# A change to a kernel

A Trainium2 kernel in raw Bass. Each change is traced through the code before it is run; then its result is given, and at the end why.

## The inputs

From the reference program:

~~~python
D_MODEL = 1024
BATCH = 1
SEQ = 256
DEPTH = 1
NSA_HEADS = 8
NSA_KV_GROUPS = 2
NSA_REP = NSA_HEADS // NSA_KV_GROUPS
NSA_DH = 64
CMP_LEN = 32
CMP_STRIDE = 16
CMP_HIDDEN = 256
SLC_BLOCK = 64
SLC_TOP_N = 16
WINDOW = 512
NSA_Q_CHUNK = 64
MLA_HEADS = 8
MLA_Q_RANK = 256
MLA_KV_RANK = 128
MLA_NOPE = 64
MLA_ROPE = 32
MLA_V = 64
MLA_Q_BLOCK = 128
ROPE_THETA = 10000.0
T5_BUCKETS = 32
T5_MAX_DIST = 128
PEER_HEADS = 8
PEER_N_KEYS = 128
PEER_N_EXPERTS = PEER_N_KEYS * PEER_N_KEYS
PEER_KEY_DIM = 128
PEER_TOPK = 16
PEER_TOKEN_CHUNK = 128
NORM_EPS = 1e-6
MASK_VALUE = -1e30
FORCE_BONUS = 1e4
NSA_Q_COLS = NSA_HEADS * NSA_DH
NSA_KV_COLS = 6 * NSA_KV_GROUPS * NSA_DH
NSA_GATE_COLS = 3 * NSA_HEADS
MERGE_GATE_COLS = 2 * D_MODEL
IN_SPLITS = (NSA_Q_COLS, NSA_KV_COLS, NSA_GATE_COLS, MLA_Q_RANK, MLA_KV_RANK, MLA_ROPE, MERGE_GATE_COLS)
IN_COLS = sum(IN_SPLITS)
kernel_name = "hybrid_nsa_mla_peer_layer"
~~~

The reference program's inputs, by name, type and shape:

~~~text
x: float32 [1, 256, 1024]
ln_mix_g: float32 [1, 1024]
w_in: float32 [1, 1024, 3768]
nsa_cmp_pos_k: float32 [1, 32, 64]
nsa_cmp_pos_v: float32 [1, 32, 64]
nsa_cmp_k_w1: float32 [1, 2048, 256]
nsa_cmp_k_w2: float32 [1, 256, 64]
nsa_cmp_v_w1: float32 [1, 2048, 256]
nsa_cmp_v_w2: float32 [1, 256, 64]
mla_q_norm_g: float32 [1, 256]
mla_kv_norm_g: float32 [1, 128]
mla_w_uq: float32 [1, 256, 768]
mla_w_ukv: float32 [1, 128, 1024]
w_branch_nsa: float32 [1, 512, 1024]
w_branch_mla: float32 [1, 512, 1024]
w_out: float32 [1, 1024, 1024]
ln_ffn_g: float32 [1, 1024]
peer_w_query: float32 [1, 1024, 1024]
peer_sub_keys: float32 [1, 8, 2, 128, 64]
peer_u: float32 [1, 16384, 1024]
peer_v: float32 [1, 16384, 1024]
t5_bias: float32 [32, 8]
ln_final_g: float32 [1024]
~~~

## The kernel

This version passes the check below. Parts that the changes do not touch are left out, as marked.

~~~python
import math
from contextlib import ExitStack
import numpy as np
import concourse.bass as bass
from concourse import mybir
P = 128
T = 256
NT = T // P
D = 1024
KT = D // P
H = 8
G = 2
R = H // G
DH = 64
CMP_LEN, CMP_STRIDE, CMP_HID = 32, 16, 256
NC = (T - CMP_LEN) // CMP_STRIDE + 1
NC0 = (P - CMP_LEN) // CMP_STRIDE + 1
LP = CMP_LEN // 2
Q_RANK, KV_RANK, NOPE, ROPE = 256, 128, 64, 32
QK = NOPE + ROPE
BUCKETS, MAX_DIST = 32, 128
NK = 128
TOPK = 16
EPS = 1e-6
MASKED = -1e30
Q_COLS = H * DH
REST = 3 * H + Q_RANK + KV_RANK + ROPE
# ... lines 28 to 33 left out
PART_A = CV0
CQ0, CKV0, KR0 = 3 * H, 3 * H + Q_RANK, 3 * H + Q_RANK + KV_RANK
DIST = T + P - 1
# ... lines 37 to 49 stand in the diff
    ctx = ExitStack()
    with ctx:
        def sb(name, shape, dt=fp32):
            return ctx.enter_context(nc.sbuf_tensor(name, shape, dt))
        def sem(name):
            return ctx.enter_context(nc.semaphore(name))
        def strided(base, dims):
            return bass.AP(base.tensor, base.offset, [base.ap[0], *dims])
        def bcast(ap, n):
            return ap.unsqueeze(len(ap.shape)).to_broadcast([*ap.shape, n])
# ... lines 60 to 66 stand in the diff
        area = early("area", [P, 8192])
        xnT = early("xnT", [P, KT * T])
# ... lines 69 to 77 stand in the diff
            v_ = base[:, offset:offset + n]
            if len(dims) == 2:
                return v_.rearrange("p (a b) -> p a b", b=dims[1])
# ... lines 81 to 86 stand in the diff
        def keep_(n):
            at[0] += n
            return part(keep, at[0] - n, n)
        win = part(big, 0, KT, PART_A)
        wb = part(big, 0, 2, 4, D)
        mgT = part(big, 8192, 2 * KT, T)
# ... lines 93 to 96 left out
        onat = [part(big, 19968 + s * 1024, NT, H * DH) for s in range(2)]
# ... lines 98 to 103 left out
        Vm = part(big, 28672, NT, H * DH)
        oT = part(big, 29696, 2 * 4, T)
        wcv = part(big, 29696, KT, 2 * P)
        blkT = part(big, 31744, 2, LP, G * NC)
        tmp = part(big, 31744, H * DH)
        w1 = part(area, 0, 2, LP, CMP_HID)
# ... lines 110 to 113 left out
        S = part(big, 24576, NT, 2 * H, NK)
# ... lines 115 to 127 left out
        yT = part(big, 0, KT, T)
        ynat = part(big, 2048, NT, D)
        sq_fin = part(big, 4096, D)
        gfin = part(big, 8192, D)
# ... lines 132 to 138 stand in the diff
        Vn = w_(NT, 2 * P)
        rest = w_(NT, REST)
        E = w_(2, 2, T)
        cT = part(work, at[0] - 2 * 2 * T, 3, T)
        hTk, hTv = w_(2, G * NC), w_(2, H * NC)
# ... lines 144 to 179 stand in the diff
        x_in, const_in, t5_in, bias_in, rev_out = (sem(n) for n in ("x_in", "const_in", "t5_in", "bias_in", "rev_out"))
        win_in = [sem(f"win_in{n}") for n in range(4)]
        merge_in = [sem(f"merge_in{n}") for n in range(2)]
# ... lines 183 to 189 stand in the diff
        dve_chain, act_chain = sem("dve_chain"), sem("act_chain")
        rev_ps, rev_sb = sem("rev_ps"), sem("rev_sb")
        ssq_ready, ms_ready, root_ready, xs_ready = (sem(n) for n in ("ssq_ready", "ms_ready", "root_ready", "xs_ready"))
        xT_ps, xnT_act, xnT_dve = sem("xT_ps"), sem("xnT_act"), sem("xnT_dve")
        job_done, job_act, job_dve = sem("job_done"), sem("job_act"), sem("job_dve")
        c_ssq, c_ms, c_root, cn_ready, kr_ready, rope_ready = (
            sem(n) for n in ("c_ssq", "c_ms", "c_root", "cn_ready", "kr_ready", "rope_ready"))
        hid_ps, hid_ready, kc_ps, kc_ready, vb_ready = (sem(n) for n in ("hid_ps", "hid_ready", "kc_ps", "kc_ready", "vb_ready"))
        L_done, L_free, max_ready, E_ready = (sem(n) for n in ("L_done", "L_free", "max_ready", "E_ready"))
# ... lines 199 to 204 stand in the diff
        br_done, br_free, merged_ready = sem("br_done"), sem("br_free"), sem("merged_ready")
        h_ps, h_ready = sem("h_ps"), sem("h_ready")
        qp_done, qp_ready, s_done, s_ready = (sem(n) for n in ("qp_done", "qp_ready", "s_done", "s_ready"))
        best_sub, best_exp, picks_ready, pT_done, pT_ready = (
            sem(n) for n in ("best_sub", "best_exp", "picks_ready", "pT_done", "pT_ready"))
# ... lines 210 to 216 stand in the diff
        J_QT = J_QN + 4
        J_MG = J_QT + 4
        JOBS = J_MG + 8
        DVE_JOBS = (J_CK, J_CV)
        UNITS = 2 + 3 * NT * H // 2
        def unit(n):
# ... lines 223 to 229 stand in the diff
            return sum(j in DVE_JOBS for j in range(n))
        def wait_job_evacuated(eng, n):
            if n in DVE_JOBS:
                eng.wait_ge(job_dve, dve_jobs_before(n) + 1)
            else:
                eng.wait_ge(job_act, act_jobs_before(n) + 1)
# ... lines 236 to 241 left out
        def _(sp):
# ... lines 243 to 247 left out
            sp.dma_start(w1[:, 0], w1k.rearrange("(k p) c -> p k c", p=P)).then_inc(w1_in, 16)
            sp.dma_start(w1[:, 1], w1v.rearrange("(k p) c -> p k c", p=P)).then_inc(w1_in, 16)
# ... lines 250 to 265 left out
            sp.wait_ge(job_done, JOBS)
            sp.dma_start(keysT, keys_t).then_inc(keys_in, 16)
            sp.wait_ge(oT_ps, 4)
            sp.dma_start(wq, w_query.rearrange("(k p) c -> p k c", p=P)).then_inc(wq_in, 16)
            sp.wait_ge(h_ps, 4)
            def load(src, slot, n):
                sp.dma_start(raw[:, slot * D:(slot + 1) * D], src[n]).then_inc(raw_in[slot], 16)
# ... lines 273 to 278 left out
            with sp.Fori(0, NK // RING) as it:
                for s in range(RING):
                    sp.wait_ge(lo_ready, (it * RING + s + NK - RING + 1) * 2)
                    load(v_t, s, it * RING + s)
            for i in range(NT):
                sp.wait_ge(out_ready, i + 1)
                sp.dma_start(out[i * P:(i + 1) * P, :], ynat[:, i]).then_inc(out_done, 16)
# ... lines 286 to 293 stand in the diff
            pool.wait_ge(rev_out, 16)
            pool.dma_start(biasM, bass.AP(rev_dram, P - 1, [[DIST - 1, P], [P * DIST, H], [1, T]])).then_inc(bias_in, 16)
            with pool.Fori(0, 2 * NK // RING) as it:
                for s in range(RING):
                    for f in range(2):
                        pool.wait_ge(hi_ready, (it * RING + s) * 2 + f + 1)
                        a, b = s * D + f * KH * P, s % 2 * D + f * KH * P
                        nc.gpsimd.tensor_tensor(lo[:, b:b + KH * P], raw[:, a:a + KH * P],
                                                as_f32(hi[:, b:b + KH * P]), ALU.subtract).then_inc(lo_ready, 1)
            pool.wait_ge(half_used, 4 * NK)
# ... lines 304 to 315 stand in the diff
                ins.then_inc(act_chain, 1)
                act.wait_ge(act_chain, chain[0])
            act.wait_ge(x_in, 16)
            for i in range(NT):
                link(nc.scalar.activation(xs[:, i], h3[:, i], ACT.Square, accum_out=ssq[:, i:i + 1]))
            nc.scalar.copy(rstd[:, 0:NT], ssq[:, 0:NT]).then_inc(ssq_ready, 1)
            act.wait_ge(ms_ready, 1)
            nc.scalar.activation(rstd[:, 0:NT], ssq[:, 0:NT], ACT.Sqrt).then_inc(root_ready, 1)
            def gained_transposes(first, gain, done):
                act.wait_ge(const_in, CONSTS * 16)
                for q in (0, 2):
                    act.wait_ge(xT_ps, first + q + 1)
                    for m in range(4):
                        k = q % 2 * 4 + m
                        last = nc.scalar.activation(xnT3[:, k, (q // 2) * P:(q // 2 + 1) * P],
                                                    ps[2 + q][:, m * P:(m + 1) * P], ACT.Copy,
                                                    scale=gain[:, k:k + 1])
# ... lines 333 to 339 stand in the diff
                act.wait_ge(job_done, n + 1)
                if n in (J_Q0, J_Q1):
                    last = nc.scalar.copy(qT[:, 2 * n:2 * n + 2], b[:, :].rearrange("p (a t) -> p a t", t=T))
                elif n == J_K:
# ... lines 344 to 359 left out
                elif n < J_QT:
                    i, half = divmod(n - J_QN, 2)
                    last = nc.scalar.copy(qn[:, i, half * 384:(half + 1) * 384], b[:, 0:384])
                elif n < J_MG:
                    i, quad = divmod(n - J_QT, 2)
                    last = nc.scalar.copy(mqT[0:QK, quad * 4:quad * 4 + 4, i * P:(i + 1) * P],
# ... lines 366 to 373 stand in the diff
                    for i in range(NT):
                        nc.scalar.activation(sq[:, 0:Q_RANK], rest[:, i, CQ0:CKV0], ACT.Square,
                                             accum_out=ssq[:, 2 + i:3 + i])
                        link(nc.scalar.activation(sq[:, Q_RANK:Q_RANK + KV_RANK], rest[:, i, CKV0:KR0], ACT.Square,
                                                  accum_out=ssq[:, 4 + i:5 + i]))
                    nc.scalar.copy(rstd[:, 2:6], ssq[:, 2:6]).then_inc(c_ssq, 1)
                if n == J_V:
                    act.wait_ge(c_ms, 1)
                    nc.scalar.activation(rstd[:, 2:6], ssq[:, 2:6], ACT.Sqrt).then_inc(c_root, 1)
            for n in range(J_KN):
# ... lines 384 to 403 stand in the diff
                    act.wait_ge(cmp_sub, n + 1)
                    ncv = NC0 if n == 0 else NC
                    e = Ec[:, n].rearrange("p (h c) -> p h c", c=NC)[:, :, 0:ncv]
                    nc.scalar.activation(e, e, ACT.Exp).then_inc(cmp_exp, 1)
                else:
                    br, i, pr = unit(n)
# ... lines 410 to 418 left out
                if n < 2:
                    nc.scalar.copy(eT[n % 2][0:H * NC, 0:P], ps[4 + n % 2][0:H * NC, 0:P]).then_inc(eT_ready, 1)
                else:
                    w = 2 * (i + 1) * P
                    nc.scalar.copy(eT[n % 2][:, 0:w], ps[4 + n % 2][:, 0:w]).then_inc(eT_ready, 1)
                for j in fill_jobs(n):
                    evacuate(j)
            for q in range(4):
# ... lines 427 to 432 stand in the diff
            nc.scalar.copy(rstd[:, 0:NT], ssq[:, 0:NT]).then_inc(ssq_ready, 1)
            act.wait_ge(ms_ready, 2)
            nc.scalar.activation(rstd[:, 0:NT], ssq[:, 0:NT], ACT.Sqrt).then_inc(root_ready, 1)
            gained_transposes(4, gffn, 2)
            for j in range(4):
                act.wait_ge(qp_done, j + 1)
                nc.scalar.copy(qpT[:, 2 * j:2 * j + 2], ps[j][:, :].rearrange("p (a t) -> p a t", t=T)).then_inc(qp_ready, 1)
            for q in range(2 * 4):
                i, f = divmod(q, 4)
                act.wait_ge(s_done, q + 1)
                nc.scalar.copy(S[:, i, 4 * f:4 * f + 4],
                               ps[(q + 4) % 8][:, :].rearrange("p (a t) -> p a t", t=NK)).then_inc(s_ready, 1)
            nc.scalar.copy(xh[:, :], xnT[:, :]).then_inc(xh_ready, 1)
            def split(c, slot, it, early_=False):
                act.wait_ge(raw_in[slot], (it + 1) * 16)
                for f in range(2):
# ... lines 449 to 451 left out
                    nc.scalar.copy(hi[:, b:b + KH * P], raw[:, a:a + KH * P]).then_inc(hi_ready, 1)
# ... lines 453 to 458 left out
            def split_w(c, s):
                nc.scalar.copy(wh[:, s % 2 * T:(s % 2 + 1) * T], big[:, ds(c * T, T)]).then_inc(wh_ready, 1)
            def v_stage(it, last_=False):
                for s in range(RING):
# ... lines 463 to 466 left out
                    act.wait_ge(half_used, c * 2 + (2 * NK + 2))
# ... lines 468 to 472 left out
            for i in range(NT):
                act.wait_ge(best_sub, i + 1)
                nc.scalar.activation(best[i], best[i], ACT.Exp).then_inc(best_exp, 1)
            with act.Fori(13, LOOPS) as it:
                u_stage(it)
            act.wait_ge(pT_done, 1)
# ... lines 479 to 486 stand in the diff
            split_w(0, 0)
            split_w(1, 1)
            with act.Fori(0, LOOPS - 1) as it:
                v_stage(it)
            for s in range(RING):
                c = (LOOPS - 1) * RING + s
                split(c + NK + 2, (s + 2) % RING, LOOPS - 1 + (s + 2) // RING + NK // RING)
                act.wait_ge(half_used, c * 2 + 2 * NK + 2)
# ... lines 495 to 500 left out
            act.wait_ge(half_used, 4 * NK)
# ... lines 502 to 513 left out
        def _(dve):
            chain = [0]
            vec = nc.vector
            def link(ins):
                chain[0] += 1
                ins.then_inc(dve_chain, 1)
                dve.wait_ge(dve_chain, chain[0])
            def self_wait(ins, sem_, count):
                ins.then_inc(sem_, 1)
                dve.wait_ge(sem_, count)
            def norm_scale(turn):
                dve.wait_ge(ssq_ready, turn + 1)
                vec.tensor_scalar(ssq[:, 0:NT], rstd[:, 0:NT], 1.0 / D, EPS, ALU.mult, ALU.add).then_inc(ms_ready, 1)
                dve.wait_ge(root_ready, turn + 1)
                link(vec.reciprocal(ssq[:, 0:NT], rstd[:, 0:NT]))
                for i in range(NT):
                    vec.tensor_scalar(xs[:, i], h3[:, i], ssq[:, i:i + 1], None, ALU.mult).then_inc(xs_ready, 1)
            def gained_transposes(first, gain):
                for q in (1, 3):
                    dve.wait_ge(xT_ps, first + q + 1)
                    for m in range(4):
                        k = q % 2 * 4 + m
                        last = vec.tensor_scalar(xnT3[:, k, (q // 2) * P:(q // 2 + 1) * P],
                                                 ps[2 + q][:, m * P:(m + 1) * P], gain[:, k:k + 1], None, ALU.mult)
                    last.then_inc(xnT_dve, 1)
            dve.wait_ge(x_in, 16)
            norm_scale(0)
# ... lines 541 to 547 stand in the diff
            vec.tensor_scalar(ssq[:, 4:6], rstd[:, 4:6], 1.0 / KV_RANK, EPS, ALU.mult, ALU.add).then_inc(c_ms, 1)
            for n, jb in enumerate(DVE_JOBS):
                dve.wait_ge(job_done, jb + 1)
                for par in range(2):
                    rows = slice(par * DH, (par + 1) * DH)
# ... lines 553 to 577 left out
            for i in range(NT):
                dve.wait_ge(job_act, act_jobs_before(J_QN + 2 * i + 1) + 1)
# ... lines 580 to 582 left out
                self_wait(last, rope_ready, i + 1)
            dve.wait_ge(kc_ready, 1)
            vec.tensor_tensor(VB[0:H * NC, :].rearrange("p (h d) -> p h d", d=DH), spread(vcs[0:H * NC, :], H),
# ... lines 586 to 610 stand in the diff
                k0 = CMP_LEN - 1 + (P if n == 0 else 0)
                dve.wait_ge(L_done, n + 1)
                self_wait(vec.scalar_tensor_tensor(
                    e, ps[2 + n][:, 0:H * 16].rearrange("p (h c) -> p h c", c=16)[:, :, 0:ncv], DH ** -0.5,
                    strided(biasM[:, 0, k0:k0 + 1], [[T, H], [CMP_STRIDE, ncv]]), ALU.mult, ALU.add), L_free, n + 1)
                link(vec.tensor_reduce(csum[:, n], e, AX.X, ALU.max))
                vec.tensor_tensor(e, e, bcast(csum[:, n], ncv), ALU.subtract).then_inc(cmp_sub, 1)
# ... lines 618 to 621 left out
            for n in range(2, UNITS):
                br, i, pr = unit(n)
# ... lines 624 to 627 left out
                scale = DH ** -0.5 if br < 2 else QK ** -0.5
                dve.wait_ge(L_done, n + 1)
                dve.wait_ge(T_done, n - 1)
                self_wait(vec.scalar_tensor_tensor(e, lg, scale, bias, ALU.mult, ALU.add), L_free, n + 1)
# ... lines 632 to 642 stand in the diff
                                            strided(mgT[:, c, 0:1], [[KT * T, 2], [1, T]]), ALU.mult), br_free, c + 1)
                self_wait(vec.tensor_tensor(mergedT[:, c], tmp[:, 0:T], tmp[:, T:2 * T], ALU.add), merged_ready, c + 1)
            for q in range(4):
# ... lines 646 to 648 left out
                last = vec.tensor_tensor(hh, hh, ps[q][:, :], ALU.add).then_inc(h_ready, 1)
# ... lines 650 to 652 left out
            dve.wait_ge(xh_ready, 1)
            vec.tensor_tensor(xl[:, :], xnT[:, :], as_f32(xh[:, :]), ALU.subtract).then_inc(xl_ready, 1)
            for i in range(NT):
# ... lines 656 to 674 left out
                vec.tensor_tensor(best[i], best[i], bcast(gsum, TOPK), ALU.subtract).then_inc(best_sub, 1)
# ... lines 676 to 686 left out
            for i in range(NT):
                dve.wait_ge(best_exp, i + 1)
                link(vec.tensor_reduce(gsum, best[i], AX.X, ALU.add))
                link(vec.reciprocal(gsum, gsum))
# ... lines 691 to 710 stand in the diff
                dve.wait_ge(g_done, n + (half * STEPS + 1))
                vec.tensor_tensor(w, ps[2 + s % 2][:, :].rearrange("p (t c) -> p t c", t=TB), w, ALU.mult).then_inc(w_done, 1)
            def rest_of_w(c, s):
                dve.wait_ge(wh_ready, c + 1)
                b = slice(s % 2 * T, (s % 2 + 1) * T)
                vec.tensor_tensor(wl[:, b], big[:, ds(c * T, T)], as_f32(wh[:, b]), ALU.subtract).then_inc(wl_ready, 1)
            dve.wait_ge(gelu_done, HALF)
# ... lines 718 to 728 left out
            dve.wait_ge(gelu_done, 2 * HALF)
# ... lines 730 to 747 left out
            dve.wait_ge(half_used, 4 * NK)
# ... lines 749 to 753 left out
            vec.tensor_scalar(ssq[:, 4:6], ssq[:, 4:6], 1.0 / D, EPS, ALU.mult, ALU.add).then_inc(f_ms, 1)
# ... lines 755 to 764 left out
        def _(pe):
            def mm(o, lhsT, rhs, start=True, stop=True, **kw):
# ... lines 767 to 773 stand in the diff
                for q in range(4):
                    i = q // 2
# ... lines 776 to 787 left out
            def job(n):
# ... lines 789 to 802 left out
                elif n in (J_CK, J_CV):
                    pe.wait_ge(win_in[2 + n - J_CK], 16)
                    src, lo = (win, CK0) if n == J_CK else (wcv, 0)
# ... lines 806 to 830 left out
                elif n < J_VM:
                    pe.wait_ge(wu_in, 32)
                    wait_job_evacuated(pe, J_CR)
                    for j in range(2):
                        hd = 2 * (n - J_KN) + j
# ... lines 836 to 840 left out
                elif n < J_QT:
                    i, half = divmod(n - J_QN, 2)
# ... lines 843 to 845 left out
                elif n < J_MG:
                    pe.wait_ge(rope_ready, NT)
                    i, quad = divmod(n - J_QT, 2)
                    for j in range(4):
                        hd = quad * 4 + j
# ... lines 851 to 857 left out
            for n in range(J_KN):
                job(n)
# ... lines 860 to 879 stand in the diff
                if n >= 2:
                    pe.wait_ge(L_free, n - 1)
                b = ps[2 + n % 2]
                if n < 2:
                    for hd in range(H):
                        g, r = divmod(hd, R)
                        rows = slice(g * DH, (g + 1) * DH)
# ... lines 887 to 890 left out
                else:
                    br, i, pr = unit(n)
                    w = (i + 1) * P
                    for j in range(2):
                        hd = 2 * pr + j
                        o = b[:, j * T:j * T + w]
                        if br < 2:
                            g, r = divmod(hd, R)
                            rows = slice(g * DH, (g + 1) * DH)
# ... lines 900 to 905 left out
            for n in range(UNITS):
# ... lines 907 to 909 left out
                else:
                    br, i, pr = unit(n)
# ... lines 912 to 918 left out
                if n + 2 < UNITS:
                    if unit(n + 2)[0] == 2:
                        wait_job_evacuated(pe, J_QT + 3)
                    logits(n + 2)
# ... lines 923 to 929 stand in the diff
                b = ps[6 + gr % 2]
                if n < 2:
                    pe.wait_ge(vb_ready, 1)
                    last = mm(b[:, :], eT[n % 2][0:H * NC, 0:P], VB[0:H * NC, :])
                else:
                    for j in range(2):
# ... lines 936 to 952 stand in the diff
                    last = transpose(ps[q][:, m * P:(m + 1) * P], onat[q // 2][:, q % 2, m * P:(m + 1) * P])
                last.then_inc(oT_ps, 1)
# ... lines 955 to 964 left out
            pe.wait_ge(merged_ready, KT)
# ... lines 966 to 976 left out
            for j in range(4):
                for m in range(2):
                    hd = 2 * j + m
# ... lines 980 to 982 left out
            for q in range(2 * 4):
# ... lines 984 to 986 left out
                for m in range(4):
                    side, hd = divmod(4 * f + m, H)
                    rows = slice(side * DH, (side + 1) * DH)
# ... lines 990 to 992 left out
            for k in range(KT):
                for i in range(NT):
                    mm(ps[4 + k // 2][:, (k % 2) * T + i * P:(k % 2) * T + (i + 1) * P], h3[:, i, k * P:(k + 1) * P],
                       identS, start=k % 2 == 0 and i == 0, stop=False, skip_group_check=True)
# ... lines 997 to 1011 left out
            def pick_weights(it, s, half):
                n = it * UNROLL + s
                pe.wait_ge(ab_ready, n + (half * STEPS + 1))
                if not (half == 0 and isinstance(it, int) and it == 0):
# ... lines 1016 to 1023 stand in the diff
                pe.wait_ge(wl_ready, c + 1)
                for k in range(KT):
                    if k % KH == 0:
                        pe.wait_ge(lo_ready, c * 2 + (2 * NK + k // KH + 1))
# ... lines 1028 to 1033 left out
            pe.wait_ge(xl_ready, 1)
# ... lines 1035 to 1071 left out
def constants():
    f = np.float32
    dist = (T - 1) - np.arange(DIST)
    n = np.maximum(dist, 0)
    half = BUCKETS // 2
    ratio = np.maximum(n, half).astype(f) / f(half)
    large = half + (np.log(ratio) / f(math.log(MAX_DIST / half)) * f(BUCKETS - half)).astype(np.int32)
    bucket = np.where(n < half, n, np.minimum(large, BUCKETS - 1))
    bucket = np.where(dist < 0, BUCKETS, bucket)
    one_hot = (np.arange(BUCKETS + 1)[:, None] == bucket[None, :]).astype(f)
    inv = f(10000.0) ** (-np.arange(0, ROPE, 2, dtype=f) / f(ROPE))
    ang = (np.arange(T, dtype=f)[:, None] * inv[None, :]).astype(f)
    tiles = lambda a: np.ascontiguousarray(a.reshape(NT, P, -1).transpose(1, 0, 2)).astype(f)
    keys, p = np.arange(T), np.arange(P)[:, None]
    causal = np.where(P + p - keys[None, :] >= 0, f(0), f(MASKED)).astype(f)
    ends = np.arange(NC) * CMP_STRIDE + CMP_LEN - 1
# ... lines 1088 to 1098 stand in the diff
def kernel(**inputs):
    import concourse.bacc as bacc
    from concourse.bass_utils import run_bass_kernel_spmd
    a = {k: np.asarray(val) for k, val in inputs.items()}
    cols = lambda g: g.reshape(-1, P).T
    pos = lambda g: g.reshape(LP, 2 * DH).T
    w = a["w_in"][0]
    kv = w[:, Q_COLS:Q_COLS + 6 * P].reshape(D, 6, G, DH)
    twice = lambda z: np.stack([z, z], axis=2).reshape(D, 2 * P)
    end = Q_COLS + 6 * P
    w_in = np.concatenate([
        w[:, :Q_COLS].reshape(D, G, R, DH).transpose(0, 2, 1, 3).reshape(D, Q_COLS),
# ... lines 1111 to 1132 stand in the diff
    aps = {k: nc.dram_tensor(k, val.shape, mybir.dt.from_np(val.dtype), kind="ExternalInput").ap()
           for k, val in arrays.items()}
    out = nc.dram_tensor("out", (T, D), mybir.dt.float32, kind="ExternalOutput").ap()
    build(nc, out=out, **aps)
    r = run_bass_kernel_spmd(nc, [arrays], core_ids=[0])
    return r.results[0]["out"].reshape(1, T, D)
~~~

## The check

Each version is built for the chip and then run in the instruction-level simulator with its race detector on. The run must end, and the outputs must be finite and agree with the reference within bounds. A version can fail by a data race, a semaphore race, a deadlock, NaN or inf, wrong values, a read of memory that it has not written, or a refusal by the build. The simulator fills memory that was never written with NaN and refuses most reads of bytes that still belong to an earlier tile.

## Change 1, to the kernel above

~~~diff
--- before.py
+++ after.py
@@ -37,13 +37,14 @@
 RING = 4
 TB = 8
 HALF = NK // 2
+KEEP = P + NK + TOPK + 2 * KT
+EARLY = 2 * LP + 3 + NT * ROPE + NT * NC + H + 2 * P + 2 * DH + T
 STEPS = HALF // 2
 UNROLL = RING // 2
 LOOPS = STEPS // UNROLL
 KH = KT // 2
-def build(nc, x, g_mix, g_ffn, g_fin, w_in, pos, w1k, w1v, w2k, w2v, q_gain, kv_gain, w_uq, w_ukv,
-          w_bn, w_bm, w_out, w_query, keys_t, u_t, v_t, t5, ident, one_hot, masked_row, cos, sin,
-          causal, cmp_mask, head_mask, iota, iota16, out):
+def build(nc, x, g_fin, w_in, w1k, w1v, w_uq, w_ukv,
+          w_bn, w_bm, w_out, w_query, keys_t, u_t, v_t, t5, one_hot, keep_pack, early_pack, out):
     fp32, u32 = mybir.dt.float32, mybir.dt.uint32
     ACT, ALU, AX = mybir.ActivationFunctionType, mybir.AluOpType, mybir.AxisListType
     ds = bass.ds
@@ -60,7 +61,7 @@
         def spread(ap, n):
             return ap.unsqueeze(1).to_broadcast([ap.shape[0], n, *ap.shape[1:]])
         big = sb("big", [P, NK * T])
-        keep = sb("keep", [P, 308])
+        keep = sb("keep", [P, KEEP + 16])
         before = ctx.enter_context(ExitStack())
         def early(name, shape, dt=fp32):
             return before.enter_context(nc.sbuf_tensor(name, shape, dt))
@@ -69,9 +70,9 @@
         h = early("h", [P, NT * D])
         ebuf = early("ebuf", [P, 1024])
         sq = early("sq", [P, 512])
-        causalS = early("causalS", [P, T])
         t5S = early("t5S", [BUCKETS + 1, H])
-        work = early("work", [P, 5790])
+        work = early("work", [P, 5280])
+        early_in = early("early_in", [P, EARLY])
         at = [0]
         def part(base, offset, *dims):
             n = int(np.prod(dims))
@@ -81,6 +82,10 @@
             if len(dims) == 3:
                 return v_.rearrange("p (a b c) -> p a b c", b=dims[1], c=dims[2])
             return v_
+        ep = [0]
+        def e_(*dims):
+            ep[0] += int(np.prod(dims))
+            return part(early_in, ep[0] - int(np.prod(dims)), *dims)
         def w_(*dims):
             at[0] += int(np.prod(dims))
             return part(work, at[0] - int(np.prod(dims)), *dims)
@@ -132,7 +137,12 @@
         xnT3 = part(xnT, 0, KT, T)
         h3 = part(h, 0, NT, D)
         identS, iotaS, iota16S = keep_(P), keep_(NK), keep_(TOPK)
-        gmix, gffn, ssq, rstd = keep_(KT), keep_(KT), keep_(8), keep_(8)
+        gmix, gffn = keep_(KT), keep_(KT)
+        assert at[0] == KEEP
+        ssq, rstd = keep_(8), keep_(8)
+        posS, qgS, kvgS, cosS, sinS = e_(2, LP), e_(2), e_(1), e_(NT, ROPE // 2), e_(NT, ROPE // 2)
+        cmaskS, hmaskS, w2kS, w2vS, causalS = e_(NT, NC), e_(H), e_(2, P), e_(2, DH), e_(T)
+        assert ep[0] == EARLY
         at[0] = 0
         qT = w_(R, T)
         kT = w_(2, T)
@@ -144,36 +154,34 @@
         kcT = w_(NC)
         vcs = w_(DH)
         Ec = w_(2, H * NC)
-        posS = w_(2, LP)
-        qgS, kvgS = w_(2), w_(1)
-        w2kS, w2vS = w_(2, P), w_(2, DH)
-        cosS, sinS = w_(NT, ROPE // 2), w_(NT, ROPE // 2)
-        cmaskS = w_(NT, NC)
-        hmaskS = w_(H)
         nmx = w_(24, 2)
         csum = w_(NT, H)
         sums = w_(6, H)
-        sc = w_(8, H)
+        sc = w_(14, H)
         eT = [part(ebuf, s * 512, 512) for s in range(2)]
         kpad = part(ebuf, 0, NT, QK)
         VB = part(sq, 0, H * DH)
         rot = [part(sq, n * P, H, ROPE // 2) for n in range(4)]
-        ohS = part(xnT, 0, DIST)[0:BUCKETS + 1, :]
-        revS = part(xnT, 512, DIST)[0:H, :]
-        assert at[0] <= 5790, at[0]
+        ohS = part(sq, 0, DIST)[0:BUCKETS + 1, :]
+        revS = part(ebuf, 512, DIST)[0:H, :]
+        hidS = part(ebuf, 512, 2 * CMP_HID)[0:G * NC, :]
+        assert at[0] <= 5280, at[0]
         before.close()
         f32r = mybir.dt.float32r
         raw = sb("raw", [P, RING * D])
         hi, lo = sb("hi", [P, 2 * D], f32r), sb("lo", [P, 2 * D], f32r)
-        A_ = sb("A", [P, 2 * TB * NK], f32r)
-        Bh_, Bl_ = sb("Bh", [P, 2 * TB * HALF], f32r), sb("Bl", [P, 2 * TB * HALF], f32r)
+        bf16 = mybir.dt.bfloat16
+        A_ = sb("A", [P, 2 * TB * NK], bf16)
+        B_ = [sb(f"B{n}", [P, 2 * TB * HALF], bf16) for n in range(3)]
         xh, xl = sb("xh", [P, KT * T], f32r), sb("xl", [P, KT * T], f32r)
         wh, wl = sb("wh", [P, 2 * T], f32r), sb("wl", [P, 2 * T], f32r)
-        marks = sb("marks", [P, TB * HALF])
-        i1T, i2T, gT, gTl = (sb(n, [P, T]) for n in ("i1T", "i2T", "gT", "gTl"))
-        gTh = sb("gTh", [P, T], f32r)
+        marks = sb("marks", [P, TB * HALF], bf16)
+        gT, g_rest, g_rest2 = (sb(n, [P, T]) for n in ("gT", "g_rest", "g_rest2"))
+        i1T, i2T = sb("i1T", [P, T], bf16), sb("i2T", [P, T], bf16)
+        gp = [sb(f"g_part{n}", [P, T], bf16) for n in range(3)]
+        iotaB = sb("iotaB", [P, NK], bf16)
         A = [part(A_, s * TB * NK, TB, NK) for s in range(2)]
-        Bh, Bl = ([part(b, s * TB * HALF, TB, HALF) for s in range(2)] for b in (Bh_, Bl_))
+        B = [[part(b, s * TB * HALF, TB, HALF) for b in B_] for s in range(2)]
         as_f32 = lambda ap: ap.bitcast(fp32)
         rev_dram = nc.dram_tensor("bias_by_distance", [H, P, DIST], fp32, kind="Internal")
         ps = [ctx.enter_context(nc.psum_tensor(f"ps{n}", [P, 512], fp32)) for n in range(8)]
@@ -183,7 +191,7 @@
         w1_in, w2_in, wu_in, wb_in, wo_in, wq_in, keys_in = (
             sem(n) for n in ("w1_in", "w2_in", "wu_in", "wb_in", "wo_in", "wq_in", "keys_in"))
         raw_in = [sem(f"raw_in{n}") for n in range(RING)]
-        xh_ready, xl_ready, gh_ready = sem("xh_ready"), sem("xl_ready"), sem("gh_ready")
+        xh_ready, xl_ready = sem("xh_ready"), sem("xl_ready")
         hi_ready, lo_ready, half_used = sem("hi_ready"), sem("lo_ready"), sem("half_used")
         wh_ready, wl_ready = sem("wh_ready"), sem("wl_ready")
         out_done, gfin_in = sem("out_done"), sem("gfin_in")
@@ -199,6 +207,8 @@
         cmp_sub, cmp_exp, cmp_ready = sem("cmp_sub"), sem("cmp_exp"), sem("cmp_ready")
         T_done, eT_ready, V_done, O_done, O_free = (sem(n) for n in ("T_done", "eT_ready", "V_done", "O_done", "O_free"))
         b_marked = sem("b_marked")
+        hid_act, hT_ps = sem("hid_act"), sem("hT_ps")
+        sig_ready = sem("sig_ready")
         half_logits = sem("half_logits")
         gate_ready = sem("gate_ready")
         oT_ps, oT_ready = sem("oT_ps"), sem("oT_ready")
@@ -210,7 +220,7 @@
         gelu_done, ab_ready, g_done, w_done = (sem(n) for n in ("gelu_done", "ab_ready", "g_done", "w_done"))
         y_act, y_dve, yn_done, f_ssq, f_ms, f_root, out_ready = (
             sem(n) for n in ("y_act", "y_dve", "yn_done", "f_ssq", "f_ms", "f_root", "out_ready"))
-        CONSTS = 15
+        CONSTS = 2
         (J_Q0, J_Q1, J_K, J_R0, J_R1, J_CK, J_CV, J_V, J_C, J_CR, J_KN) = range(11)
         J_VM = J_KN + 4
         J_QN = J_VM + 2
@@ -223,7 +233,7 @@
             m = n - 2
             return m // 8, m // 4 % 2, m % 4
         def group(n):
-            return n if n < 2 else 2 + (n - 2) // 4
+            return n if n < 2 else 2 + (n - 2) // 2
         def act_jobs_before(n):
             return sum(j not in DVE_JOBS for j in range(n))
         def dve_jobs_before(n):
@@ -286,8 +296,7 @@
             sp.wait_ge(out_done, NT * 16)
         @block.gpsimd
         def _(pool):
-            pool.dma_start(t5S[0:BUCKETS, :], t5).then_inc(t5_in, 16)
-            pool.dma_start(t5S[BUCKETS:BUCKETS + 1, :], masked_row).then_inc(t5_in, 16)
+            pool.dma_start(t5S[:, :], t5).then_inc(t5_in, 16)
             pool.dma_start(ohS, one_hot).then_inc(t5_in, 16)
             pool.wait_ge(rev_sb, 1)
             pool.dma_start(rev_dram.ap(), spread(revS, P)).then_inc(rev_out, 16)
@@ -304,12 +313,8 @@
             pool.dma_start(gfin, g_fin.partition_broadcast(P)).then_inc(gfin_in, 16)
         @block.scalar
         def _(act):
-            for dst, src in ((identS, ident), (gmix, g_mix), (posS, pos), (qgS, q_gain), (kvgS, kv_gain),
-                             (cosS, cos), (sinS, sin), (causalS[:, :], causal), (cmaskS, cmp_mask),
-                             (hmaskS[0:H * NC, :], head_mask), (iotaS, iota), (iota16S, iota16), (gffn, g_ffn),
-                             (w2kS, w2k.rearrange("(k p) c -> p k c", p=P)),
-                             (w2vS, w2v.rearrange("(k p) c -> p k c", p=P))):
-                act.dma_start(dst, src).then_inc(const_in, 16)
+            act.dma_start(keep[:, 0:KEEP], keep_pack).then_inc(const_in, 16)
+            act.dma_start(early_in[:, :], early_pack).then_inc(const_in, 16)
             chain = [0]
             def link(ins):
                 chain[0] += 1
@@ -333,7 +338,6 @@
                     last.then_inc(xnT_act, 1)
             act.wait_ge(rev_ps, 1)
             nc.scalar.copy(revS, ps[6][0:H, 0:DIST]).then_inc(rev_sb, 1)
-            act.wait_ge(rev_out, 16)
             gained_transposes(0, gmix, 0)
             def evacuate(n):
                 b = ps[n % 2]
@@ -366,8 +370,7 @@
                                           b[0:QK, :].rearrange("p (a t) -> p a t", t=P))
                 else:
                     c = n - J_MG
-                    last = nc.scalar.activation(mgT[:, 2 * c:2 * c + 2], b[:, :].rearrange("p (a t) -> p a t", t=T),
-                                                ACT.Sigmoid)
+                    last = nc.scalar.copy(mgT[:, 2 * c:2 * c + 2], b[:, :].rearrange("p (a t) -> p a t", t=T))
                 last.then_inc(job_act, 1)
                 if n == J_R1:
                     act.wait_ge(job_act, act_jobs_before(J_R1) + 1)
@@ -384,20 +387,23 @@
                 if n not in DVE_JOBS:
                     evacuate(n)
             act.wait_ge(hid_ps, 1)
-            for hid in range(2):
-                nc.scalar.activation(hTk[:, hid], ps[6][:, hid * 32:hid * 32 + G * NC], ACT.Gelu)
-                src = ps[6][:, (2 + hid) * 32:(2 + hid) * 32 + G * NC].rearrange("p (g c) -> p g c", g=G)
-                last = nc.scalar.activation(hTv[:, hid].rearrange("p (g r c) -> p g r c", g=G, r=R),
-                                            src.unsqueeze(2).to_broadcast([P, G, R, NC]), ACT.Gelu)
-            last.then_inc(hid_ready, 1)
+            act.wait_ge(rev_out, 16)
+            nc.scalar.activation(hidS, ps[6][0:G * NC, :], ACT.Gelu).then_inc(hid_act, 1)
             for n in range(J_KN, J_QT):
                 evacuate(n)
+            act.wait_ge(hT_ps, 1)
+            for hid in range(2):
+                nc.scalar.copy(hTk[:, hid], ps[7][:, hid * 32:hid * 32 + G * NC])
+                src = ps[7][:, (2 + hid) * 32:(2 + hid) * 32 + G * NC].rearrange("p (g c) -> p g c", g=G)
+                last = nc.scalar.copy(hTv[:, hid].rearrange("p (g r c) -> p g r c", g=G, r=R),
+                                      src.unsqueeze(2).to_broadcast([P, G, R, NC]))
+            last.then_inc(hid_ready, 1)
             act.wait_ge(kc_ps, 1)
             for g in range(G):
-                nc.scalar.copy(kcT[g * DH:(g + 1) * DH, :], ps[7][g * DH:(g + 1) * DH, g * NC:(g + 1) * NC])
-            nc.scalar.copy(vcs[0:H * NC, :], ps[7][0:H * NC, 64:64 + DH]).then_inc(kc_ready, 1)
+                nc.scalar.copy(kcT[g * DH:(g + 1) * DH, :], ps[6][g * DH:(g + 1) * DH, g * NC:(g + 1) * NC])
+            nc.scalar.copy(vcs[0:H * NC, :], ps[6][0:H * NC, 64:64 + DH]).then_inc(kc_ready, 1)
             for i in range(NT):
-                last = nc.scalar.activation(rest[:, i, 0:3 * H], rest[:, i, 0:3 * H], ACT.Sigmoid)
+                last = nc.scalar.activation(rest[:, i, 0:3 * H], rest[:, i, 0:3 * H], ACT.Exp, scale=-1.0)
             last.then_inc(gate_ready, 1)
             for n in range(UNITS):
                 if n < 2:
@@ -427,6 +433,11 @@
                 act.wait_ge(oT_ps, q + 1)
                 nc.scalar.copy(oT[:, (q // 2) * 4:(q // 2) * 4 + 4, (q % 2) * P:(q % 2 + 1) * P],
                                ps[q][:, :].rearrange("p (a t) -> p a t", t=P)).then_inc(oT_ready, 1)
+            for c in range(KT):
+                m = strided(mgT[:, c, 0:1], [[KT * T, 2], [1, T]])
+                if c == 0:
+                    act.wait_ge(job_act, act_jobs_before(JOBS))
+                nc.scalar.activation(m, m, ACT.Sigmoid).then_inc(sig_ready, 1)
             act.wait_ge(h_ready, 4)
             for i in range(NT):
                 link(nc.scalar.activation(S[:, i].rearrange("p a b -> p (a b)")[:, 0:D], h3[:, i], ACT.Square, accum_out=ssq[:, i:i + 1]))
@@ -479,8 +490,6 @@
             for s, dst in enumerate((i1T, i2T, gT)):
                 last = nc.scalar.copy(dst[:, :], ps[2 + s // 2][:, (s % 2) * T:(s % 2 + 1) * T])
             last.then_inc(pT_ready, 1)
-            act.wait_ge(pT_ready, 1)
-            nc.scalar.copy(gTh[:, :], gT[:, :]).then_inc(gh_ready, 1)
             with act.Fori(LOOPS, 2 * LOOPS) as it:
                 u_stage(it)
             act.wait_ge(w_done, STEPS)
@@ -541,7 +550,6 @@
             vec.memset(kpad, 0.0)
             vec.memset(Ec, 0.0)
             dve.wait_ge(const_in, CONSTS * 16)
-            dve.wait_ge(rev_out, 16)
             gained_transposes(0, gmix)
             dve.wait_ge(c_ssq, 1)
             vec.tensor_scalar(ssq[:, 2:4], rstd[:, 2:4], 1.0 / Q_RANK, EPS, ALU.mult, ALU.add)
@@ -586,25 +594,38 @@
                               bcast(hmaskS[0:H * NC, :], DH), ALU.mult).then_inc(vb_ready, 1)
             dve.wait_ge(bias_in, 16)
             dve.wait_ge(gate_ready, 1)
+            gates = rest[:, :, 0:3 * H]
+            link(vec.tensor_scalar(gates, gates, 1.0, None, ALU.add))
+            link(vec.reciprocal(gates, gates))
             def combine(gr):
-                i = gr % 2
-                gate = rest[:, i, 0:3 * H].rearrange("p (h b) -> p b h", b=3)
                 dve.wait_ge(O_done, gr + 1)
+                bank = ps[6 + gr % 2]
                 if gr < 2:
+                    i, br, hs, dst = gr, 0, slice(0, H), onat[0]
                     link(vec.reciprocal(sc[:, gr], csum[:, i]))
-                    link(vec.tensor_tensor(sc[:, gr], sc[:, gr], gate[:, 0], ALU.mult))
+                    o = bank[:, :].rearrange("p (h d) -> p h d", d=DH)
                 else:
-                    link(vec.reciprocal(sc[:, gr], sums[:, gr - 2]))
-                    if gr < 6:
-                        link(vec.tensor_tensor(sc[:, gr], sc[:, gr], gate[:, gr // 2], ALU.mult))
-                o = ps[6 + gr % 2][:, :].rearrange("p (h d) -> p h d", d=DH)
-                dst = onat[gr // 6][:, i].rearrange("p (h d) -> p h d", d=DH)
-                if gr < 2 or gr >= 6:
-                    self_wait(vec.tensor_tensor(dst, o, bcast(sc[:, gr], DH), ALU.mult), O_free, gr + 1)
+                    br, i, quad = (gr - 2) // 4, gr // 2 % 2 ^ 1, gr % 2
+                    hs, dst = slice(4 * quad, 4 * quad + 4), onat[br // 2]
+                    link(vec.reciprocal(sc[:, gr, hs], sums[:, br * 2 + i, hs]))
+                    o = (strided(bank[:, quad * DH:quad * DH + 1], [[P, 4], [1, DH]]) if br < 2 else
+                         strided(bank[:, 0:1], [[2 * P, 2], [P + DH, 2], [1, DH]]))
+                w = sc[:, gr, hs]
+                if br < 2:
+                    gate = rest[:, i, 0:3 * H].rearrange("p (h b) -> p b h", b=3)
+                    link(vec.tensor_tensor(w, w, gate[:, 0 if gr < 2 else br + 1, hs], ALU.mult))
+                d = dst[:, i, hs.start * DH:hs.stop * DH]
+                nh = hs.stop - hs.start
+                if gr < 2 or br == 2:
+                    shape = (lambda z: z.rearrange("p (a b d) -> p a b d", b=2, d=DH)) if br == 2 else (
+                        lambda z: z.rearrange("p (h d) -> p h d", d=DH))
+                    wb_ = bcast(w.rearrange("p (a b) -> p a b", b=2) if br == 2 else w, DH)
+                    self_wait(vec.tensor_tensor(shape(d), o, wb_, ALU.mult), O_free, gr + 1)
                 else:
-                    self_wait(vec.tensor_tensor(tmp.rearrange("p (h d) -> p h d", d=DH), o, bcast(sc[:, gr], DH), ALU.mult),
+                    t = tmp[:, 0:nh * DH]
+                    self_wait(vec.tensor_tensor(t.rearrange("p (h d) -> p h d", d=DH), o, bcast(w, DH), ALU.mult),
                               O_free, gr + 1)
-                    link(vec.tensor_tensor(onat[0][:, i], onat[0][:, i], tmp, ALU.add))
+                    link(vec.tensor_tensor(d, d, t, ALU.add))
             for n in range(2):
                 ncv = NC0 if n == 0 else NC
                 e = Ec[:, n].rearrange("p (h c) -> p h c", c=NC)[:, :, 0:ncv]
@@ -632,11 +653,12 @@
                 vec.tensor_reduce(nmx[:, n - 2], e, AX.X, ALU.max, negate=True).then_inc(max_ready, 1)
                 if n in (3, 4):
                     combine(n - 3)
-                elif n >= 7 and (n - 7) % 4 == 0:
-                    combine(2 + (n - 7) // 4)
-            combine(7)
+                if n >= 5 and n % 2:
+                    combine(2 + (n - 5) // 2)
+            combine(13)
             for c in range(KT):
                 dve.wait_ge(br_done, c + 1)
+                dve.wait_ge(sig_ready, c + 1)
                 b = ps[c % 2 + 4]
                 t2 = strided(tmp[:, 0:1], [[T, 2], [1, T]])
                 self_wait(vec.tensor_tensor(t2, b[:, :].rearrange("p (a t) -> p a t", t=T),
@@ -691,20 +713,26 @@
                 self_wait(vec.tensor_tensor(picks[2][:, i].rearrange("p (h k) -> p h k", h=H), best[i], bcast(gsum, TOPK),
                                             ALU.mult), picks_ready, i + 1)
             bigT = part(big, 0, NK, T).rearrange("p c t -> p t c")
-            dve.wait_ge(gh_ready, 1)
-            link(vec.tensor_tensor(gTl[:, :], gT[:, :], as_f32(gTh[:, :]), ALU.subtract))
+            vec.tensor_copy(iotaB[:, :], iotaS)
+            dve.wait_ge(pT_ready, 1)
+            link(vec.tensor_copy(gp[0][:, :], gT[:, :]))
+            link(vec.tensor_tensor(g_rest[:, :], gT[:, :], gp[0][:, :], ALU.subtract))
+            link(vec.tensor_copy(gp[1][:, :], g_rest[:, :]))
+            link(vec.tensor_tensor(g_rest2[:, :], g_rest[:, :], gp[1][:, :], ALU.subtract))
+            link(vec.tensor_copy(gp[2][:, :], g_rest2[:, :]))
             def spread_picks(it, s, half):
                 n = it * UNROLL + s
                 tok = ds(n * TB, TB)
                 a, b = A[s % 2], part(marks, 0, TB, HALF)
                 if not (half == 0 and isinstance(it, int) and it == 0 and s == 0):
                     dve.wait_ge(ab_ready, n + half * STEPS)
-                vec.tensor_tensor(a, spread(iotaS, TB), bcast(i1T[:, tok], NK), ALU.is_equal)
-                vec.tensor_tensor(b, spread(iotaS[:, half * HALF:(half + 1) * HALF], TB),
+                vec.tensor_tensor(a, spread(iotaB[:, :], TB), bcast(i1T[:, tok], NK), ALU.is_equal)
+                vec.tensor_tensor(b, spread(iotaB[:, half * HALF:(half + 1) * HALF], TB),
                                   bcast(i2T[:, tok], HALF), ALU.is_equal).then_inc(b_marked, 1)
                 dve.wait_ge(b_marked, n + (half * STEPS + 1))
-                vec.tensor_tensor(Bh[s % 2], b, bcast(as_f32(gTh[:, :])[:, tok], HALF), ALU.mult)
-                vec.tensor_tensor(Bl[s % 2], b, bcast(gTl[:, tok], HALF), ALU.mult).then_inc(ab_ready, 1)
+                for m in range(3):
+                    last = vec.tensor_tensor(B[s % 2][m], b, bcast(gp[m][:, tok], HALF), ALU.mult)
+                last.then_inc(ab_ready, 1)
             def weigh(it, s, half):
                 n = it * UNROLL + s
                 w = bigT[:, ds(n * TB, TB), half * HALF:(half + 1) * HALF]
@@ -767,7 +795,7 @@
                 return nc.tensor.matmul(o, lhsT, rhs, start=start, stop=stop, **kw)
             def transpose(o, a):
                 return nc.tensor.transpose(o, a, identS[0:a.shape[0], 0:a.shape[0]])
-            pe.wait_ge(t5_in, 48)
+            pe.wait_ge(t5_in, 32)
             mm(ps[6][0:H, 0:DIST], t5S[:, :], ohS).then_inc(rev_ps, 1)
             def transpose_xs(turn):
                 pe.wait_ge(const_in, CONSTS * 16)
@@ -860,20 +888,24 @@
             pe.wait_ge(w1_in, 32)
             pe.wait_ge(job_dve, 2)
             for kv in range(2):
-                for hid in range(2):
-                    c = (kv * 2 + hid) * 32
-                    for l in range(LP):
-                        last = mm(ps[6][:, c:c + G * NC], w1[:, kv, l, hid * P:(hid + 1) * P], blkT[:, kv, l],
-                                  start=l == 0, stop=l == LP - 1)
+                for l in range(LP):
+                    last = mm(ps[6][0:G * NC, kv * CMP_HID:(kv + 1) * CMP_HID], blkT[:, kv, l], w1[:, kv, l],
+                              start=l == 0, stop=l == LP - 1)
             last.then_inc(hid_ps, 1)
-            for n in range(J_KN, J_QT):
+            for n in range(J_KN, J_VM):
+                job(n)
+            pe.wait_ge(hid_act, 1)
+            for m in range(4):
+                last = transpose(ps[7][:, m * 32:m * 32 + G * NC], hidS[:, m * P:(m + 1) * P])
+            last.then_inc(hT_ps, 1)
+            for n in range(J_VM, J_QT):
                 job(n)
             pe.wait_ge(hid_ready, 1)
             for hid in range(2):
-                mm(ps[7][:, 0:G * NC], w2kS[:, hid], hTk[:, hid],
+                mm(ps[6][:, 0:G * NC], w2kS[:, hid], hTk[:, hid],
                    start=hid == 0, stop=hid == 1)
             for hid in range(2):
-                last = mm(ps[7][0:H * NC, 64:64 + DH], hTv[:, hid], w2vS[:, hid], start=hid == 0, stop=hid == 1)
+                last = mm(ps[6][0:H * NC, 64:64 + DH], hTv[:, hid], w2vS[:, hid], start=hid == 0, stop=hid == 1)
             last.then_inc(kc_ps, 1)
             pe.wait_ge(kc_ready, 1)
             def logits(n):
@@ -923,7 +955,7 @@
                 for j in fill_jobs(n):
                     job(j)
                 gr = group(n)
-                first = n < 2 or (n - 2) % 4 == 0
+                first = n < 2 or n % 2 == 0
                 if first and gr >= 2:
                     pe.wait_ge(O_free, gr - 1)
                 pe.wait_ge(eT_ready, n + 1)
@@ -936,17 +968,13 @@
                         hd = 2 * pr + j
                         for k in range(i + 1):
                             c = (j * (i + 1) + k) * P
-                            if br < 2:
-                                v0 = br * P + hd // R * DH
-                                val = Vn[:, k, v0:v0 + DH]
-                            else:
-                                val = Vm[:, k, hd * DH:(hd + 1) * DH]
-                            last = mm(b[:, hd * DH:(hd + 1) * DH], eT[n % 2][:, c:c + P], val, start=k == 0, stop=k == i)
+                            val = Vn[:, k, br * P:(br + 1) * P] if br < 2 else Vm[:, k, hd // 2 * P:(hd // 2 + 1) * P]
+                            last = mm(b[:, hd % 4 * P:(hd % 4 + 1) * P], eT[n % 2][:, c:c + P], val, start=k == 0, stop=k == i)
                 last.then_inc(V_done, 1)
-                if n < 2 or (n - 2) % 4 == 3:
+                if n < 2 or n % 2:
                     pe.wait_ge(V_done, n + 1)
                     pe.sem_inc(O_done, 1)
-            pe.wait_ge(O_free, 8)
+            pe.wait_ge(O_free, 14)
             wait_job_evacuated(pe, JOBS - 1)
             for q in range(4):
                 for m in range(4):
@@ -1016,8 +1044,8 @@
                     pe.wait_ge(w_done, n + (half * STEPS - 1))
                 for t in range(TB):
                     o = ps[2 + s % 2][:, t * HALF:(t + 1) * HALF]
-                    mm(o, A[s % 2][:, t], Bh[s % 2][:, t], stop=False)
-                    last = mm(o, A[s % 2][:, t], Bl[s % 2][:, t], start=False)
+                    for m in range(3):
+                        last = mm(o, A[s % 2][:, t], B[s % 2][m][:, t], start=m == 0, stop=m == 2)
                 last.then_inc(g_done, 1)
             def expert_outputs(it, s):
                 c = it * RING + s
@@ -1088,11 +1116,10 @@
     return {
         "ident": np.eye(P, dtype=f),
         "one_hot": one_hot,
-        "masked_row": np.full((1, H), MASKED, f),
         "cos": tiles(np.cos(ang)), "sin": tiles(np.sin(ang)),
         "causal": causal,
         "cmp_mask": tiles((np.arange(T)[:, None] >= ends[None, :]).astype(f)),
-        "head_mask": np.repeat(np.eye(H, dtype=f), NC, axis=0),
+        "head_mask": np.concatenate([np.repeat(np.eye(H, dtype=f), NC, axis=0), np.zeros((P - H * NC, H), f)]),
         "iota": np.tile(np.arange(NK, dtype=f), (P, 1)),
         "iota16": np.tile(np.arange(TOPK, dtype=f), (P, 1)),
     }
@@ -1111,22 +1138,26 @@
         kv[:, 2].reshape(D, P), kv[:, 4].reshape(D, P), kv[:, 3].reshape(D, P), kv[:, 5].reshape(D, P),
         w[:, end:end + REST], twice(kv[:, 0]), twice(kv[:, 1]), w[:, end + REST:]], axis=1)
     w2k = a["nsa_cmp_k_w2"][0]
+    c = constants()
+    rows = lambda z: z.reshape(2, P, -1).transpose(1, 0, 2)
+    pack = lambda *z: np.concatenate([t.reshape(P, -1) for t in z], axis=1)
     arrays = {
         "x": a["x"].reshape(T, D),
-        "g_mix": cols(a["ln_mix_g"][0]), "g_ffn": cols(a["ln_ffn_g"][0]), "g_fin": a["ln_final_g"],
+        "g_fin": a["ln_final_g"],
         "w_in": w_in,
-        "pos": np.stack([pos(a["nsa_cmp_pos_k"][0]), pos(a["nsa_cmp_pos_v"][0])], axis=1),
         "w1k": a["nsa_cmp_k_w1"][0], "w1v": a["nsa_cmp_v_w1"][0],
-        "w2k": np.concatenate([w2k, w2k], axis=1), "w2v": a["nsa_cmp_v_w2"][0],
-        "q_gain": cols(a["mla_q_norm_g"][0]), "kv_gain": cols(a["mla_kv_norm_g"][0]),
         "w_uq": a["mla_w_uq"][0], "w_ukv": a["mla_w_ukv"][0],
         "w_bn": a["w_branch_nsa"][0], "w_bm": a["w_branch_mla"][0], "w_out": a["w_out"][0],
         "w_query": a["peer_w_query"][0],
         "keys_t": a["peer_sub_keys"][0].transpose(1, 3, 0, 2).reshape(P, H, NK),
         "u_t": a["peer_u"][0].reshape(NK, NK, KT, P).transpose(1, 3, 2, 0).reshape(NK, P, KT * NK),
         "v_t": a["peer_v"][0].reshape(NK, NK, D).transpose(1, 0, 2),
-        "t5": a["t5_bias"],
-        **constants(),
+        "t5": np.concatenate([a["t5_bias"], np.full((1, H), MASKED, np.float32)]),
+        "one_hot": c["one_hot"],
+        "keep_pack": pack(c["ident"], c["iota"], c["iota16"], cols(a["ln_mix_g"][0]), cols(a["ln_ffn_g"][0])),
+        "early_pack": pack(pos(a["nsa_cmp_pos_k"][0]), pos(a["nsa_cmp_pos_v"][0]), cols(a["mla_q_norm_g"][0]),
+                           cols(a["mla_kv_norm_g"][0]), c["cos"], c["sin"], c["cmp_mask"], c["head_mask"],
+                           rows(np.concatenate([w2k, w2k], axis=1)), rows(a["nsa_cmp_v_w2"][0]), c["causal"]),
     }
     arrays = {k: np.ascontiguousarray(val) for k, val in arrays.items()}
     nc = bacc.Bacc("TRN2", target_bir_lowering=False, num_devices=1)
~~~

### Trace

1. The hunks in order.
 - Constants: `KEEP`, `EARLY`, and a shorter `build` signature.
 - `keep` narrows; `causalS` is dropped, `work` is 5280 and `early_in` is new.
 - `e_` carves `early_in`; the constants leave `work`; `sc` grows to 14 rows.
 - `ohS` and `revS` move from `xnT` to `sq` and `ebuf`; `hidS` is placed at `ebuf` 512.
 - Late buffers: `A_` becomes bf16, `Bh_`/`Bl_` become three bf16 `B_`, `marks`, `i1T`, `i2T` become bf16, and `g_rest`, `g_rest2`, `gp`, `iotaB` are added.
 - Semaphores: `gh_ready` goes; `hid_act`, `hT_ps`, `sig_ready` arrive. `CONSTS` is 2 and `t5_in` is awaited at 32.
 - `group` has two units per group, so 14 groups.
 - Constants come by two packed DMAs.
 - The hidden layer is computed as rows in `ps[6]`, transposed into `ps[7]`, and kc/vc move to `ps[6]`.
 - Gates go through Exp, add and reciprocal; merge gates take a late Sigmoid.
 - `combine` and the PV matmuls are re-laid.
 - The weight g is split into three bf16 parts.
 - The host packs the arrays.

2. Packing. KEEP = 128+128+16+16 = 288, and `keep_` gives 128+128+16+8+8 = 288; with ssq and rstd it is 304 = KEEP+16. EARLY = 32+3+64+30+8+256+128+256 = 777. The `e_` calls give 32+2+1+32+32+30+8+256+128+256 = 777. `early_pack` has the same order and widths: pos 16+16, gains 2+1, cos/sin 32+32, mask 30, head mask 8 (padded from 120 to 128 rows), w2k 256, w2v 128, causal 256. Both asserts hold, and every `arrays` key has its parameter.

3. Space, in words per partition. big 32768 + keep 304 + area 8192 + xnT 2048 + h 2048 + ebuf 1024 + sq 512 + t5S 8 + work 5280 + early_in 777 = 52961 words = 211844 bytes. Against about 208 KiB this fits, with about 1,000 bytes over. The old total was 52954 words.

4. Startup. Pool issues two t5 DMAs, so 32 is their full count. Does `ohS` in `sq` get overwritten before it is read? The Square into `sq` at J_R1 is on ACT after `act.wait_ge(rev_ps, 1)`, which follows the matmul that reads `ohS`. `revS` occupies `ebuf` 512..894 and the `kpad` memset covers 0..191, so they are disjoint. `hidS` is written after `act.wait_ge(rev_out, 16)`. These close.

5. Hidden layer. PE writes `ps[6][0:30, 0:512]` and increments `hid_ps`; ACT writes `hidS` and increments `hid_act`; PE waits for it before the four transposes into `ps[7]`. ACT waits `hT_ps` after evacuating J_KN..J_QT-1. Is there a cycle? PE's transposes wait for `hid_act`, which precedes those evacuations, and stand behind jobs J_KN to J_VM-1, which need only evacuations that ACT makes before its `hT_ps` wait; jobs J_VM on follow the transposes without waiting for ACT's `hT_ps` wait. There is no cycle. kc in `ps[6]` comes after `hid_ready`, and ACT's read of `ps[6]` is before `hid_act`. Closed.

6. Groups. n=2,3 give group 2, n=4,5 give 3, and n=24,25 give 13. DVE calls combine(0) at n=3, combine(1) at 4, combine(2) at 5, combine(12) at 25, then combine(13); that is 14 in all, matching `pe.wait_ge(O_free, 14)`. PE at n=4 waits O_free 2, which combine(1) gives in DVE unit 4. That unit needs logits(4), issued at PE n=2, and T_done 3. PE at n=6 waits 3, from DVE unit 5, which needs T_done 4. No cycle appears. For gr=2,3,4,5, `gr // 2 % 2 ^ 1` is 0,0,1,1, which matches units. Bank columns for br 2 are 0, 192, 256, 448, equal to `hd%4*128 + hd%2*64`. For br<2 the offset `quad*DH` picks KV group hd//4. Closed.

7. Merge gates. ACT waits for all of its job increments before the Sigmoid, and DVE waits `sig_ready` c+1. Closed.

8. Weights. `gp`, `g_rest` and `g_rest2` are each linked before the next read. Indices up to 127 are exact in bf16. A and B are both bf16 operands, with `start=m == 0, stop=m == 2` in consecutive groups, so each slice's three parts add up before the next slice's `start` clears bits. Closed.

9. Late-buffer aliasing. `before.close()` frees the early region and late tensors reuse it. Counted from the end of `keep`, the early layout is: area 0..8192, xnT 8192..10240, h 10240..12288, ebuf 12288..13312, sq to 13824, t5S to 13832, work beyond.
 Old late layout: raw 0..4096, hi to 6144, lo to 8192, `A_` (2048 words) to 10240, Bh and Bl (1024 each) to 12288, `xh` 12288..14336. So old `xh` started exactly where h ended.
 New late layout: raw, hi, lo are unchanged to 8192. `A_` is 2\*8\*128 bf16 = 4096 bytes = 1024 words, to 9216. Each `B_` is 2\*8\*64 bf16 = 512 words, so three reach 10752. `xh` is 10752..12800 and `xl` 12800..14848.
 Thus `xh` now covers h from its column 512 to its end (10752..12288). The total late size, 17600 words, still fits under the early 19889.

10. Is h still live when `xh` is written? The writer is ACT, straight after the score copies:
 `act.wait_ge(s_done, q + 1)` for q = 0..7, the `S` copies, then `nc.scalar.copy(xh[:, :], xnT[:, :]).then_inc(xh_ready, 1)`.
 No wait lies between. The last PE event ACT has observed is the eighth score group, `s_done` = 8.
 PE's reader follows its score loop in program order:
 `mm(ps[4 + k // 2][:, ...], h3[:, i, k * P:(k + 1) * P], identS, start=k % 2 == 0 and i == 0, stop=False, ...)` for k in 0..7, i in 0..1.
 These put the residual into banks 4..7. With i=0 and k=4..7 they read h columns 512..1023; with i=1 and k=0..7, columns 1024..2047. All of those are bytes of the new `xh`.

11. Could something order the two? The engines run independently and synchronise only through semaphores, as the Trainium skill says in its architecture overview. `s_done` 8 precedes the h3 matmuls on PE, so it does not cover their reads. PE's later wait, `pe.wait_ge(xl_ready, 1)`, stands after the h3 loop and would in any case order the write before later work, not the reads before the write. The lines of the score loop body left out on PE cannot signal completion of matmuls issued after that loop. In the old layout no wait was needed, since `xh` did not touch h.
 ACT's order is xnT to `xh` over all 128 partitions while PE starts its 16 fp32 identity matmuls. The first conflicting read is k=0, i=1. Read and write are unordered on every schedule; where ACT gets ahead, normalised activations enter the residual instead of h.

12. The other new overlaps. `B_` now covers xnT from 9216 as well as h, to 10752, and `A_` covers xnT as before; their DVE writes come after `dve.wait_ge(pT_ready, 1)`. That follows PE's `pT_done`, which the matmuls on h3 appear to precede; the exact line is left out, and the finding does not depend on it. `xl` lies over ebuf, sq and work, past h, as before.

13. Weighing. The packing, the re-grouped attention and the bf16 split all hold in the printed lines. The one fault is the moved `xh`: shrinking `A_` and the B buffers slid it 1536 words down onto h, which PE still reads as the residual. It needs no particular timing for a detector that works on ordering. Wrong values would be a later consequence. The forecast is a data race between ACT's write of `xh` and PE's reads of `h3`.

Verdict before the run: it fails with a data race (chance of passing: 5 in 100).

### Result

The version failed with a data race.

~~~text
RaceCondition: Single-core race (core 0)
WRITE(xh) without proper synchronization with prior op READ(h) which is PE instruction #777, but this WRITE is only synchronized with PE instructions through #775.
Prior Instruction I-3477 :  PE Matmult out=[dt.float32@ps4_set+128:[[512, 128], [1, 128]]] in=[dt.float32@keep_set:[[304, 128], [1, 128]], dt.float32@h_set+1024:[[2048, 128], [1, 128]]] start_tensor_calc=False stop_tensor_calc=False tile_size=(128, 128) tile_position=(0, 0) 
Current Instruction I-590 : ACT TensorCopy out=[dt.float32r@xh_set:[[2048, 128], [1, 2048]]] in=[dt.float32@xnT_set:[[2048, 128], [1, 2048]]]  update:S[xh_ready]++1
~~~

## Trying a fix

Steps 9 and 10 found this fault. The WRITE(xh) is ACT's copy from `xnT`; the READ(h) is PE instruction #777, the matmul into `ps4` from `h` column 1024, hence k=0, i=1. ACT is synchronized with PE only through #775.

~~~diff
--- before.py
+++ after.py
@@ -174,10 +174,11 @@
         A_ = sb("A", [P, 2 * TB * NK], bf16)
         B_ = [sb(f"B{n}", [P, 2 * TB * HALF], bf16) for n in range(3)]
+        marks = sb("marks", [P, TB * HALF], bf16)
+        gT, g_rest, g_rest2 = (sb(n, [P, T]) for n in ("gT", "g_rest", "g_rest2"))
+        gp = [sb(f"g_part{n}", [P, T], bf16) for n in range(3)]
+        i1T = sb("i1T", [P, T], bf16)
         xh, xl = sb("xh", [P, KT * T], f32r), sb("xl", [P, KT * T], f32r)
         wh, wl = sb("wh", [P, 2 * T], f32r), sb("wl", [P, 2 * T], f32r)
-        marks = sb("marks", [P, TB * HALF], bf16)
-        gT, g_rest, g_rest2 = (sb(n, [P, T]) for n in ("gT", "g_rest", "g_rest2"))
-        i1T, i2T = sb("i1T", [P, T], bf16), sb("i2T", [P, T], bf16)
-        gp = [sb(f"g_part{n}", [P, T], bf16) for n in range(3)]
+        i2T = sb("i2T", [P, T], bf16)
         iotaB = sb("iotaB", [P, NK], bf16)
         A = [part(A_, s * TB * NK, TB, NK) for s in range(2)]
~~~

`marks` 256, `gT` and the two rests 768, `gp` 384 and `i1T` 128 words fill 10752..12288, so `xh` starts at 12288, just past `h`, and the total stays 17600. The buffers now over `h` are written only after `pT_done` or `pT_ready`, which likely follow PE's `h3` reads, as `B_` already needs. `iotaB` does not move. The remaining risk is a second fault in the large change that this race hid. Chance of passing: 85 in 100.

The patched version passed the check.

The run confirms that the new placement removes the race and hides no second fault from this check; the patched version was not run on a chip. The patch cures the fault by layout, adds no wait and keeps the whole change. `A_`, `B_` and the smaller tiles still reuse old bytes of `xnT` and `h`. Their order after PE's reads rested on a guess at left-out lines, which the simulator's pass bears out.

## Why change 1 failed

The deciding rule is that engines synchronise only through semaphores, as the Trainium skill's architecture overview says, and a late buffer's first write therefore needs such an order after the last read or write that another engine makes of the old bytes it reuses. Before the change `xh` began exactly where `h` ended, so that placement, not a wait, protected it. A chip could also put `xh` values into the residual; not run there.

The trace in hindsight. The forecast before the first run was right, and steps 9 to 11 decided it.

Step 12 is false in "`xl` lies over ebuf, sq and work, past h, as before". The old `xl` was at 14336 to 16384, inside work alone; the failing version's is at 12800 to 14848 and newly covers part of ebuf, all of sq and t5S. It is past h in both.

Step 12 also rested on left-out lines for the place of `pT_done`. The patched version keeps the bf16 split, the regrouping and the packing, and its pass settles those steps for the simulator only.

To carry over. When a change resizes or reorders buffers that reuse a closed region, recompute the start of every buffer declared after them. For each one that now covers old bytes it did not cover before, find what orders its first write after the last read or write of those bytes; where another engine made it, that takes a semaphore wait, as it does in this kernel where a DMA made it.
